# A change to a kernel

A Trainium2 kernel in Tile. Each change is traced through the code before it is run; then its result is given, and at the end why.

## The reference

~~~python
import math
import jax, jax.numpy as jnp
from jax import lax
import numpy as np
D_MODEL = 1024
BATCH = 1
SEQ = 1024
DEPTH = 1
CHUNK = 64
HEAD_DIM = 64
N_HEADS_FOX = 8
N_HEADS_CHUNK = 8
WIDTH_FOX = N_HEADS_FOX * HEAD_DIM
WIDTH_CHUNK = N_HEADS_CHUNK * HEAD_DIM
LEFT_CHUNKS = 8
BAND_CHUNKS = LEFT_CHUNKS + 1
REL_CLIP = 128
Q_BLOCK = 128
D_FF = 2816
CONV_WIDTH = 3
LN_EPS = 1e-5
N_MOD = 6
PROJ_SIZES = (WIDTH_FOX, WIDTH_FOX, WIDTH_FOX, N_HEADS_FOX,
              WIDTH_CHUNK, WIDTH_CHUNK, WIDTH_CHUNK, D_MODEL, D_MODEL)
PROJ_COLS = sum(PROJ_SIZES)
kernel_name = "fox_chunkattn_gated_hybrid_deepnorm_adaln"
def _layer_norm(x, gain=None, bias=None):
    xf = x.astype(jnp.float32)
    mu = jnp.mean(xf, axis=-1, keepdims=True)
    var = jnp.mean(jnp.square(xf - mu), axis=-1, keepdims=True)
    y = (xf - mu) * lax.rsqrt(var + LN_EPS)
    if gain is not None:
        y = y * gain.astype(jnp.float32) + bias.astype(jnp.float32)
    return y.astype(x.dtype)
def _forgetting_attention(q, k, v, f_logit):
    b, s, h, dh = q.shape
    n_blk = s // Q_BLOCK
    log_f = jax.nn.log_sigmoid(f_logit.astype(jnp.float32))
    cum = jnp.cumsum(log_f, axis=1).transpose(0, 2, 1)
    scale = 1.0 / math.sqrt(dh)
    k_pos = jnp.arange(s)
    q_blocks = q.reshape(b, n_blk, Q_BLOCK, h, dh).transpose(1, 0, 2, 3, 4)
    cum_blocks = cum.reshape(b, h, n_blk, Q_BLOCK).transpose(2, 0, 1, 3)
    neg = jnp.finfo(jnp.float32).min
    def block(args):
        qb, cq, i = args
        q_pos = i * Q_BLOCK + jnp.arange(Q_BLOCK)
        logits = jnp.einsum('bqhd,bkhd->bhqk', qb, k).astype(jnp.float32) * scale
        logits = logits + cq[:, :, :, None] - cum[:, :, None, :]
        mask = k_pos[None, :] <= q_pos[:, None]
        logits = jnp.where(mask[None, None], logits, neg)
        p = jax.nn.softmax(logits, axis=-1).astype(v.dtype)
        return jnp.einsum('bhqk,bkhd->bqhd', p, v)
    out = lax.map(block, (q_blocks, cum_blocks, jnp.arange(n_blk)))
    return out.transpose(1, 0, 2, 3, 4).reshape(b, s, h * dh)
def _chunk_band_attention(q, k, v, rel_table):
    b, s, h, dh = q.shape
    n_c = s // CHUNK
    band = BAND_CHUNKS * CHUNK
    qc = q.reshape(b, n_c, CHUNK, h, dh)
    pad = ((0, 0), (LEFT_CHUNKS, 0), (0, 0), (0, 0), (0, 0))
    kp = jnp.pad(k.reshape(b, n_c, CHUNK, h, dh), pad)
    vp = jnp.pad(v.reshape(b, n_c, CHUNK, h, dh), pad)
    band_idx = jnp.arange(n_c)[:, None] + jnp.arange(BAND_CHUNKS)[None, :]
    kb = kp[:, band_idx].reshape(b, n_c, band, h, dh)
    vb = vp[:, band_idx].reshape(b, n_c, band, h, dh)
    valid = jnp.repeat(band_idx >= LEFT_CHUNKS, CHUNK, axis=1)
    q_off = LEFT_CHUNKS * CHUNK + np.arange(CHUNK)
    rel = np.clip(q_off[:, None] - np.arange(band)[None, :], -REL_CLIP, REL_CLIP) + REL_CLIP
    bias = rel_table[:, rel].astype(jnp.float32)
    scale = 1.0 / math.sqrt(dh)
    logits = jnp.einsum('bcqhd,bckhd->bchqk', qc, kb).astype(jnp.float32) * scale
    logits = logits + bias[None, None]
    logits = jnp.where(valid[None, :, None, None, :], logits, jnp.finfo(jnp.float32).min)
    p = jax.nn.softmax(logits, axis=-1).astype(v.dtype)
    out = jnp.einsum('bchqk,bckhd->bcqhd', p, vb)
    return out.reshape(b, s, h * dh)
def _causal_depthwise_conv(u, w, bias):
    s = u.shape[1]
    up = jnp.pad(u, ((0, 0), (CONV_WIDTH - 1, 0), (0, 0)))
    y = bias
    for j in range(CONV_WIDTH):
        y = y + w[j] * up[:, j:j + s]
    return y
def setup_inputs(seed: int = 0) -> dict:
    key = jax.random.key(seed)
    ks = jax.random.split(key, 20)
    beta = (8.0 * DEPTH) ** -0.25
    f32 = jnp.float32
    nrm = lambda k, shape: jax.random.normal(k, shape, f32)
    col_scale = np.concatenate([
        np.ones(2 * WIDTH_FOX), beta * np.ones(WIDTH_FOX), 0.5 * np.ones(N_HEADS_FOX),
        np.ones(2 * WIDTH_CHUNK), beta * np.ones(WIDTH_CHUNK), np.ones(2 * D_MODEL)]).astype(np.float32)
    w_in = nrm(ks[2], (DEPTH, D_MODEL, PROJ_COLS)) * (D_MODEL ** -0.5) * jnp.asarray(col_scale)
    b_f = jnp.linspace(1.0, 5.0, N_HEADS_FOX, dtype=f32)[None, :] + 0.1 * nrm(ks[3], (DEPTH, N_HEADS_FOX))
    rel_bias = 0.5 * nrm(ks[4], (DEPTH, N_HEADS_CHUNK, 2 * REL_CLIP + 1))
    w_br_fox = nrm(ks[5], (DEPTH, WIDTH_FOX, D_MODEL)) * WIDTH_FOX ** -0.5
    w_br_chunk = nrm(ks[6], (DEPTH, WIDTH_CHUNK, D_MODEL)) * WIDTH_CHUNK ** -0.5
    w_out = nrm(ks[7], (DEPTH, D_MODEL, D_MODEL)) * (D_MODEL ** -0.5) * beta
    w_up = nrm(ks[8], (DEPTH, D_MODEL, 2 * D_FF)) * D_MODEL ** -0.5
    conv_w = 0.3 * nrm(ks[9], (DEPTH, CONV_WIDTH, 2 * D_FF)) + jnp.array([0.0, 0.0, 1.0], f32)[None, :, None]
    conv_b = 0.01 * nrm(ks[10], (DEPTH, 2 * D_FF))
    w_down = nrm(ks[11], (DEPTH, D_FF, D_MODEL)) * (D_FF ** -0.5) * beta
    w_ada = 0.2 * nrm(ks[12], (DEPTH, D_MODEL, N_MOD * D_MODEL)) * D_MODEL ** -0.5
    b_ada = 0.01 * nrm(ks[13], (DEPTH, N_MOD * D_MODEL))
    ln1_g = 1.0 + 0.05 * nrm(ks[14], (DEPTH, D_MODEL))
    ln1_b = 0.01 * nrm(ks[15], (DEPTH, D_MODEL))
    ln2_g = 1.0 + 0.05 * nrm(ks[16], (DEPTH, D_MODEL))
    ln2_b = 0.01 * nrm(ks[17], (DEPTH, D_MODEL))
    x = nrm(ks[0], (BATCH, SEQ, D_MODEL))
    c = nrm(ks[1], (BATCH, D_MODEL))
    return {"x": x, "c": c, "w_in": w_in, "b_f": b_f, "rel_bias": rel_bias,
            "w_br_fox": w_br_fox, "w_br_chunk": w_br_chunk, "w_out": w_out,
            "w_up": w_up, "conv_w": conv_w, "conv_b": conv_b, "w_down": w_down,
            "w_ada": w_ada, "b_ada": b_ada, "ln1_g": ln1_g, "ln1_b": ln1_b,
            "ln2_g": ln2_g, "ln2_b": ln2_b}
def reference(x, c, w_in, b_f, rel_bias, w_br_fox, w_br_chunk, w_out, w_up, conv_w,
              conv_b, w_down, w_ada, b_ada, ln1_g, ln1_b, ln2_g, ln2_b):
    alpha = (2.0 * DEPTH) ** 0.25
    b, s, _ = x.shape
    split_points = list(np.cumsum(PROJ_SIZES)[:-1])
    cond = jax.nn.silu(c)
    for l in range(DEPTH):
        mod = cond @ w_ada[l] + b_ada[l]
        sh1, sc1, g1, sh2, sc2, g2 = jnp.split(mod[:, None, :], N_MOD, axis=-1)
        h = _layer_norm(x) * (1.0 + sc1) + sh1
        proj = h @ w_in[l]
        q_a, k_a, v_a, f_a, q_c, k_c, v_c, gate_a, gate_c = jnp.split(proj, split_points, axis=-1)
        heads_a = lambda t: t.reshape(b, s, N_HEADS_FOX, HEAD_DIM)
        heads_c = lambda t: t.reshape(b, s, N_HEADS_CHUNK, HEAD_DIM)
        o_a = _forgetting_attention(heads_a(q_a), heads_a(k_a), heads_a(v_a), f_a + b_f[l])
        o_c = _chunk_band_attention(heads_c(q_c), heads_c(k_c), heads_c(v_c), rel_bias[l])
        merged = (jax.nn.sigmoid(gate_a) * (o_a @ w_br_fox[l])
                  + jax.nn.sigmoid(gate_c) * (o_c @ w_br_chunk[l]))
        mix = merged @ w_out[l]
        x = _layer_norm(alpha * x + (1.0 + g1) * mix, ln1_g[l], ln1_b[l])
        h = _layer_norm(x) * (1.0 + sc2) + sh2
        u = _causal_depthwise_conv(h @ w_up[l], conv_w[l], conv_b[l])
        a, val = jnp.split(u, 2, axis=-1)
        y = (jax.nn.silu(a) * val) @ w_down[l]
        x = _layer_norm(alpha * x + (1.0 + g2) * y, ln2_g[l], ln2_b[l])
    return x
_drawn_inputs = setup_inputs
def setup_inputs(seed=0):
    import zlib
    import numpy as np
    out = dict(_drawn_inputs(seed))
    spreads = {}
    factors = {'rel_bias': 6.987, 'conv_b': 8.0, 'b_ada': 6.538, 'ln1_b': 5.338, 'ln2_b': 5.76}
    for name, (base, spread) in spreads.items():
        noise = np.random.default_rng([zlib.crc32(name.encode()), seed]).standard_normal(out[name].shape)
        drawn = base * np.exp(spread * noise) if base else spread * noise
        out[name] = __import__('jax').numpy.asarray(drawn.astype(out[name].dtype))
    for name, factor in factors.items():
        out[name] = (out[name] * factor).astype(out[name].dtype)
    return out
~~~

## The kernel

This version passes the check below. Parts that the changes do not touch are left out, as marked.

~~~python
# ... lines 1 to 4 stand in the diff
import concourse.bass as bass
import concourse.tile as tile
from concourse import mybir
from concourse._compat import with_exitstack
F32 = mybir.dt.float32
F32R = mybir.dt.float32r
AF = mybir.ActivationFunctionType
ALU = mybir.AluOpType
PSUM = bass.MemoryType.PSUM
DRAM = bass.MemoryType.DRAM
P = 128
S = 1024
D = 1024
NT = S // P
KD = D // P
H = 512
DFF = 2816
NFF = DFF // P
# ... lines 23 to 29 left out
HEAD = 8
EARLY = 3
NPAIR = NFF // 2
FIRST = 4
# ... lines 34 to 36 left out
def body(ctx, tc, a, out):
    nc = tc.nc
    ve, se, pe, po, sy = nc.vector, nc.scalar, nc.tensor, nc.gpsimd, nc.sync
    uid = [0]
    def nm(s):
        uid[0] += 1
        return f"{s}_{uid[0]}"
# ... lines 44 to 48 left out
    dram = ctx.enter_context(tc.tile_pool(name="dram", bufs=1, space=DRAM))
    wp = ctx.enter_context(tc.tile_pool(name="wp", bufs=2))
    edge = ctx.enter_context(tc.tile_pool(name="edge", bufs=1, side="right"))
    po.memset(edge.tile([P, 56], F32, name="edge", tag="edge"), 0.0)
    def ctile(name, shape, src=None, dt=F32):
        t = const.tile(shape, dt, name=name, tag=name)
        if src is not None:
# ... lines 56 to 66 left out
    cond = ctile("cond", [P, KD])
    sums = ctile("sums", [P, 2 * NHEAD * NT])
    se.activation(out=cond, in_=ccol, func=AF.Silu)
    od = dram.tile([2, 8, P, H], F32, name="od", tag="od")
    gd = dram.tile([2, 16, P, H], F32, name="gd", tag="gd")
# ... lines 72 to 76 left out
    td = dram.tile([NPAIR, 4, P, H], F32, name="td", tag="td")
    wd = dram.tile([HEAD, 4, P, H], F32, name="wd", tag="wd")
# ... lines 79 to 81 left out
        st = wp.tile(shape, F32, name=nm("ws"), tag="ws")
        sy.dma_start(out=st, in_=src)
        return st
    def split(st, shape, pool=None):
        n = 2 if pool is None else 1
        hi = (pool or wp).tile(shape, F32R, name=nm("wh"), tag="wh", bufs=n)
        lo = (pool or wp).tile(shape, F32R, name=nm("wl"), tag="wl", bufs=n)
        se.copy(out=hi, in_=st)
        po.tensor_sub(out=lo, in0=st, in1=hi)
        return hi, lo
    def split_w(src, shape, pool=None):
        return split(load_w(src, shape), shape, pool)
    def split_scaled(pool, tag, src, row, dst, eng=None):
        st = pool.tile([P, D], F32, name=nm("ws"), tag=tag, bufs=2 if tag == "ws" else 1)
        sy.dma_start(out=st, in_=src)
        ve.tensor_tensor(out=st, in0=st, in1=row, op=ALU.mult)
        se.copy(out=dst[0], in_=st)
        (eng or po).tensor_sub(out=dst[1], in0=st, in1=dst[0])
        return dst
    def norm_scale(src, n=2, st=None):
        if st is None:
            st = small.tile([P, n, 6], F32, name=nm("st"), tag=f"st{n}", bufs=4 if n == 2 else 1)
            for i in range(n):
                ve.bn_stats(out=st[:, i, :], in_=src[:, i * D // n : (i + 1) * D // n])
# ... lines 106 to 110 left out
        se.activation(out=sd, in_=mv[:, 1:2], func=AF.Sqrt, bias=epst[:, 0:1])
# ... lines 112 to 115 left out
        ve.tensor_scalar(out=t, in0=t, scalar1=-0.5, scalar2=1.5, op0=ALU.mult, op1=ALU.add)
# ... lines 117 to 119 left out
    def normalise(dst, src, on_act=False, st=None):
        mv, r = norm_scale(src, 2, st)
        if on_act:
            b = small.tile([P, 1], F32, name=nm("nb"), tag="nb")
            ve.scalar_tensor_tensor(out=b, in0=mv[:, 0:1], scalar=-1.0, in1=r, op0=ALU.mult, op1=ALU.mult)
            se.activation(out=dst, in_=src, func=AF.Identity, scale=r, bias=b)
        else:
            ve.tensor_scalar(out=dst, in0=src, scalar1=mv[:, 0:1], scalar2=r, op0=ALU.subtract, op1=ALU.mult)
    def ada_src(v, c0, n):
        return a["w_ada"][:, v * D + c0 : v * D + c0 + n].rearrange("(k p) n -> p k n", p=P)
    def ada_acc(acc, k, w):
        if k == 0:
            ve.tensor_scalar_mul(acc, w, cond[:, 0:1])
        else:
            ve.scalar_tensor_tensor(out=acc, in0=w, scalar=cond[:, k : k + 1], in1=acc, op0=ALU.mult, op1=ALU.add)
    def ada_bias(ps, v, c0, n, plus_one):
        sl = slice(v * KD + c0 // P, v * KD + (c0 + n) // P)
        ps = ps[:, 0 : n // P]
        if plus_one:
            ve.scalar_tensor_tensor(out=modc[:, sl], in0=ps, scalar=1.0, in1=bada[:, sl], op0=ALU.add, op1=ALU.add)
        else:
            ve.tensor_tensor(out=modc[:, sl], in0=ps, in1=bada[:, sl], op=ALU.add)
    def ada_sums(ps, acc, n):
        for j in range(n // P):
            pe.matmul(ps[:, j : j + 1], acc[:, j * P : (j + 1) * P], ones[:, 0:1], start=True, stop=True)
# ... lines 145 to 168 stand in the diff
        se.copy(out=row, in_=ps[0:1, 0:n])
    def ada_turn(ps, row, v, c0, n, plus_one):
        for j in range(n // P):
            pe.matmul(ps[:, j : j + 1], row[0:1, j * P : (j + 1) * P], ones[0:1, 0:1], start=True, stop=True)
        ada_bias(ps, v, c0, n, plus_one)
    def spread_row(pool, psp, v, row, scale=1.0):
        for half in range(2):
            ps = psp.tile([P, H], F32, name=nm("psrow"), tag="mm")
            for j in range(4):
                c = pool.tile([P, P], F32, name=nm("gc"), tag="gc", bufs=2)
                sl = v * KD + 4 * half + j
                ve.tensor_scalar_mul(c, ones, modc[:, sl : sl + 1])
                pe.matmul(ps[:, j * P : (j + 1) * P], c, ident, start=True, stop=True)
            se.mul(out=row[:, halves(half)], in_=ps, mul=scale)
            yield
    def transposed(psp, tag, tmpp, tiles, js, dst, sc, sh, lo_engs, hb=2):
        for i, j in enumerate(js):
# ... lines 186 to 189 left out
            se.activation(out=h32, in_=ps, func=AF.Identity, scale=modc[:, sc * KD + j : sc * KD + j + 1],
                          bias=modc[:, sh * KD + j : sh * KD + j + 1])
            hi, lo = dst(j)
# ... lines 193 to 195 left out
        pe.matmul(ps, wh, xh, start=start, stop=False)
        pe.matmul(ps, wh, xl, start=False, stop=False)
        pe.matmul(ps, wl, xh, start=False, stop=stop)
    def halves(half):
        return slice(half * H, (half + 1) * H)
    order = [c for p in zip(range(HEAD), range(HEAD, 2 * HEAD)) for c in p] + list(range(2 * HEAD, NFF))
    h1_cm, h1p = opened(name="h1", bufs=1)
    h1h = [h1p.tile([P, S], F32R, name=f"h1h{k}", tag=f"h1h{k}") for k in range(KD)]
    h1l = [h1p.tile([P, S], F32R, name=f"h1l{k}", tag=f"h1l{k}") for k in range(KD)]
    es = ExitStack()
    pmm = es.enter_context(tc.tile_pool(name="pmm", bufs=3, space=PSUM, reuse_waits="tile"))
# ... lines 207 to 211 left out
    s1_cm, s1 = opened(name="s1", bufs=1, side="right")
    class Stream:
# ... lines 214 to 219 left out
        def load(self):
            if self.pl < len(self.parts) and self.pl - self.ps < 2:
                _, (src, shape) = self.parts[self.pl]
                self.loaded.append((load_w(src, shape), shape))
                self.pl += 1
                return True
            return False
        def split(self):
            if self.loaded and self.live < 2:
                u = self.parts[self.ps][0]
                self.ready.setdefault(u, []).append(split(*self.loaded.pop(0)))
                self.ps += 1
                self.live += 1
                return True
            return False
        def prime(self, u):
            while len(self.ready.get(u, [])) < len(self.units[u].parts):
                if not self.loaded:
                    self.load()
                assert self.split()
        def step(self):
            unit = self.units[self.cur]
            if self.gen is None:
                self.prime(self.cur)
                self.gen = unit.run(self.ready.pop(self.cur, []))
            cost = next(self.gen, None)
            if cost is None:
                self.live -= len(unit.parts)
# ... lines 248 to 256 stand in the diff
                self.step()
    class Unit:
        def __init__(self, parts, run, cost):
            self.parts, self.run, self.cost = parts, run, cost
# ... lines 261 to 266 stand in the diff
            tiles = [ap0.tile([P, 2, NT, P], F32R, name=nm("vs"), tag="vs", bufs=3) for _ in range(2)]
            v_now[br, grp] = tiles
            for t in range(NT):
                ps = pmm.tile([P, H], F32, name=nm("psv"), tag="mm")
                for k in range(KD):
                    wh, wl = ws[k // 4]
# ... lines 273 to 276 left out
                    pe.matmul(ps[:, 0:n], xl, r[0], start=False, stop=k == KD - 1)
# ... lines 278 to 281 left out
                if n == 264:
                    ve.tensor_tensor(out=zf[:, t, :], in0=ps[:, 256:264], in1=bfr[:, t, :], op=ALU.add)
                yield 2.6
        parts = [(a[f"w_v{br}{grp}"][kk], [P, 4, n]) for kk in range(2)]
        return Unit(parts, run, 20.8)
    def run_f(_):
# ... lines 288 to 294 left out
        se.activation(out=na, in_=na, func=AF.Exp)
        se.activation(out=na, in_=na, func=AF.Ln, bias=ones[:, 0:1])
        ve.tensor_sub(out=mn, in0=mn, in1=na)
        ps = pst.tile([P, H], F32, name="psf", tag="t")
# ... lines 299 to 304 left out
        for t in range(1, NT):
            ve.tensor_tensor(out=off[:, t, :], in0=off[:, t - 1, :], in1=tot[:, t - 1, :], op=ALU.add)
        cum = fp.tile([P, NHEAD, NT], F32, name="cum", tag="cum", bufs=1)
        ve.tensor_tensor(out=cum.rearrange("p h t -> p t h"), in0=ps[:, 0:n].rearrange("p (t h) -> p t h", t=NT),
                         in1=off, op=ALU.add)
# ... lines 310 to 312 left out
        se.mul(out=fr, in_=ps3[0:n, 0:P], mul=-1.0 / SCALE)
        sy.dma_start(out=fd, in_=fr)
        yield 1.0
    def qk_tiles(ip, which):
        dst = [ap0.tile([P, S], F32R, name=nm("qm"), tag=("qs", "m1")[which], bufs=4) for _ in range(2)]
        qk.setdefault(ip, []).append(dst)
        return dst
    def qk_half(dst, w, half):
        sl = halves(half)
        ps = pmm.tile([P, H], F32, name=nm("psq"), tag="mm")
        for k in range(KD):
            mm3(ps, w[0][:, k, :], w[1][:, k, :], h1h[k][:, sl], h1l[k][:, sl], k == 0, k == KD - 1)
            if k == 3:
                yield 2.6
        for i in range(2):
            own, other = slice(i * DH, (i + 1) * DH), slice((1 - i) * DH, (2 - i) * DH)
            se.copy(out=dst[i][own, sl], in_=ps[own, :])
            ve.tensor_sub(out=dst[i][other, sl], in0=ps[own, :], in1=dst[i][own, sl])
        yield 2.6
    def unit_qk(ip, *which):
        def run(ws):
            dst = [qk_tiles(ip, w) for w in which]
            for half in range(2):
                for i in range(len(which)):
                    yield from qk_half(dst[i], ws[i], half)
        return Unit([(a["w_qk"][2 * ip + w], [P, KD, P]) for w in which], run, 10.4 * len(which))
    gates = iter([2 * c + b for c in range(KD) for b in range(2)])
    def unit_g():
        gi = next(gates)
        def run(ws):
            wh, wl = ws[0]
            for half in range(2):
                sl = halves(half)
                ps = pmm.tile([P, H], F32, name=nm("psg"), tag="mm")
                for k in range(KD):
                    mm3(ps, wh[:, k, :], wl[:, k, :], h1h[k][:, sl], h1l[k][:, sl], k == 0, k == KD - 1)
                    if k == 3:
# ... lines 350 to 356 stand in the diff
        br, pr = divmod(ip, 4)
        h = 2 * pr + i
        q, m = qk[ip]
        m1 = m[i]
        m2 = ap.tile([P, S], F32R, name=nm("m2"), tag="m2", bufs=2)
        sy.dma_start(out=m2[0:DH, :].bitcast(F32), in_=m1[DH:P, :].bitcast(F32))
        sy.dma_start(out=m2[DH:P, :].bitcast(F32), in_=m1[0:DH, :].bitcast(F32))
# ... lines 364 to 366 left out
        else:
# ... lines 368 to 370 left out
            po.memset(b[0:DH, 576:640], NEG)
            po.memset(b[DH:P, 0:64], NEG)
        return q[i], m1, m2, b, br, h
    def first_block(br, qi):
        return 0 if br == 0 else max(0, qi - 4)
    masks = {}
# ... lines 377 to 383 stand in the diff
    def scores(n_, i):
        (ip, hi_, g), hd = steps[n_], heads[steps[n_][:2]]
        q, m1, m2, bias, br, h = hd
        qi = 2 * g + i
        lo = first_block(br, qi)
        nk = (qi + 1 - lo) * P
        st = ap.tile([P, S], F32, name=nm("s"), tag="s", bufs=3)
# ... lines 391 to 397 left out
        for off, n, used in parts:
            ps = pss.tile([P, H], F32, name=nm("pss"), tag="s")
            qt = q[:, qi * P : (qi + 1) * P]
            ks = slice(lo * P + off, lo * P + off + n)
            pe.matmul(ps[:, 0:n], qt, m1[:, ks], start=True, stop=False)
            pe.matmul(ps[:, 0:n], qt, m2[:, ks], start=False, stop=True)
            if br == 0:
                cut = qi * P - off
                segs = [(0, min(used, cut), bias[:, off : off + min(used, cut)])] if cut > 0 else []
                if cut < used:
                    segs.append((cut, used, masked(n_, i)))
# ... lines 409 to 411 left out
            for s0_, s1_, b in segs:
                mnew = small.tile([P, 1], F32, name=nm("mx"), tag="mx", bufs=8)
                ve.tensor_tensor_reduce(
                    out=st[:, off + s0_ : off + s1_], in0=ps[:, s0_:s1_], in1=b, scale=-SCALE,
                    scalar=BIG if prev is None else prev, op0=ALU.add, op1=ALU.min, accum_out=mnew,
                )
                prev = mnew
        col = (2 * ip + hi_) * NT + qi
        se.activation(out=st[:, 0:nk], in_=st[:, 0:nk], func=AF.Exp, scale=-1.0, bias=prev, accum_out=sums[:, col : col + 1])
        return st[:, 0:nk]
    def inverted(ip):
        n = 4 * NT
        ps = pst.tile([P, H], F32, name=nm("psr"), tag="t")
        pe.transpose(ps[0:n, 0:P], sums[:, 2 * ip * NT : 2 * ip * NT + n], ident)
        rt = ap.tile([n, P], F32, name=nm("rt"), tag="rt", bufs=1)
        ve.reciprocal(out=rt, in_=ps[0:n, 0:P])
        sy.dma_start(out=rd[2 * ip : 2 * ip + 4].rearrange("h (t s) -> (h t) s", t=NT), in_=rt)
# ... lines 429 to 433 left out
    def probs(hd, g, i, st, pt):
# ... lines 435 to 442 left out
        while j <= qi:
# ... lines 444 to 454 left out
    def weighted(hd, g, which, pt, o32):
# ... lines 456 to 458 left out
        ps = pso.tile([P, H], F32, name=nm("pso"), tag="o")
        for j in range(nj):
            for c in range(2):
                pe.matmul(ps[:, 0:256], vs[:, h % 2, j0 + j, :], pt[j // 4][:, c, j % 4, :], start=j == 0 and c == 0,
                          stop=j == nj - 1 and c == 1)
        own, other = slice(which * DH, (which + 1) * DH), slice((1 - which) * DH, (2 - which) * DH)
# ... lines 465 to 507 stand in the diff
        (6, lambda: [unit_qk(7, 0), unit_qk(7, 1), unit_g(), unit_g()]),
        (7, lambda: [unit_qk(2, 0), unit_qk(2, 1), unit_v(0, 1)]),
        (2, lambda: [unit_qk(3, 0), unit_qk(3, 1), unit_g(), unit_g(), unit_g()]),
# ... lines 511 to 518 left out
    xt = [(s1 if t < 4 else s0).tile([P, D], F32, name=f"xt{t}", tag=f"xt{t}") for t in range(NT)]
    W = 256
    def load_x(t):
        sy.dma_start(out=xt[t], in_=a["x"][t * P : (t + 1) * P, :])
    aw = {}
    def load_ada(v, c):
        aw[v, c] = s1.tile([P, KD, W], F32, name=nm("wa"), tag=f"wa{v}", bufs=3)
        sy.dma_start(out=aw[v, c], in_=ada_src(v, c * W, W))
    def small_ps():
        return pss.tile([P, H], F32, name=nm("psada"), tag="s")
    def first_turned(q, js):
        transposed(pst, "t", s0, xt[4 * q : 4 * q + 4], js, lambda j: (h1h[j][:, halves(q)], h1l[j][:, halves(q)]),
# ... lines 531 to 533 left out
    for c in range(4):
        for v in (0, 1):
            load_ada(v, c)
        if c == 0:
            stream.load()
            stream.load()
# ... lines 540 to 542 left out
    stream.split()
    stream.split()
# ... lines 545 to 549 left out
    for c in range(4):
        row = None
        if c < ROWS:
            row = s1.tile([1, W], F32, name=nm("row"), tag="row", bufs=2)
            ada_row(small_ps(), row, aw[0, c], W)
        for v in (0, 1):
            if v or row is None:
                acc = s1.tile([P, W], F32, name=nm("acc"), tag=f"acc{v}", bufs=1)
                for k in range(KD):
                    ada_acc(acc, k, aw[v, c][:, k, :])
                ada_fold(small_ps(), acc, v, c * W, W, v == 1)
        if row is not None:
# ... lines 562 to 564 left out
    for kk in range(2):
# ... lines 566 to 568 left out
        se.copy(out=hi, in_=v_raw[kk])
        po.tensor_sub(out=lo, in0=v_raw[kk], in1=hi)
        v_ws.append((hi, lo))
    s1_cm.__exit__(None, None, None)
    ap0 = es.enter_context(tc.tile_pool(name="attn0", bufs=4, reuse_waits="tile"))
# ... lines 574 to 576 left out
    for _ in range(4):
        next(v_gen)
    for t in range(4, NT):
        normalise(xt[t], xt[t], True)
    first_turned(1, range(KD))
    s0_cm.__exit__(None, None, None)
    stream.finish(1)
    for _ in v_gen:
        pass
# ... lines 586 to 588 left out
    steps = [(ip, i, g) for ip, _ in plan for i in range(2) for g in range(4)]
    heads = {}
    def ensure(n):
        if n < len(steps):
            ip, i, _ = steps[n]
            if (ip, i) not in heads:
                heads[ip, i] = prep(ip, i)
    def cost_of(n):
        ip, _, g = steps[n]
        return 0.62 * pv_span(ip // 4, g)[1]
    ensure(0)
# ... lines 600 to 608 stand in the diff
        main = sum(cost_of(n) for n in range(8 * u, 8 * u + 8))
        spent = passed = 0.0
        for n in range(8 * u, 8 * u + 8):
            ip, i, g = steps[n]
            hd = heads[ip, i]
            pt = pv_tiles(ip // 4, g)
            for qt in range(2):
                if n + 1 < len(steps):
                    nip, ni, ng = steps[n + 1]
                    if (nip, ni) not in heads:
                        while (nip not in qk or len(qk[nip]) < 2 or stream.cur <= done + 1) and nip != ip:
                            spent += stream.step()
                        ensure(n + 1)
                    sts[n + 1, qt] = scores(n + 1, qt)
                probs(hd, g, qt, sts.pop((n, qt)), pt)
# ... lines 624 to 637 stand in the diff
            if g == 1:
                m = n + 3
                if m < len(steps):
                    nip = steps[m][0]
                    if nip == ip or (nip in qk and len(qk[nip]) == 2 and stream.cur >= done + 2):
                        ensure(m)
        stream.finish(upto)
        done = upto
# ... lines 646 to 653 stand in the diff
    se.dma_start(out=convp, in_=a["conv_p"])
    g1row = g1p.tile([P, D], F32, name="g1row", tag="g1row")
    o_cm, op_ = opened(name="o", bufs=1, side="right")
    def load_o(half, pool, tag, bufs, rpool, rtag):
        os_ = {}
        for i in (4, 6, 2, 0):
            st = pool.tile([P, 2, H], F32, name=nm("ost"), tag=tag, bufs=bufs)
            sy.dma_start(out=st, in_=od[half, i : i + 2].rearrange("b p s -> p b s"))
            rt = rpool.tile([P, 2, H], F32, name=nm("ort"), tag=rtag, bufs=4)
            for h in range(2):
                row = rd.rearrange("(p h) s -> h p s", h=2)[h, i : i + 2, halves(half)]
# ... lines 665 to 668 left out
            se.copy(out=hi, in_=st)
            ve.tensor_sub(out=lo, in0=st, in1=hi)
            for b in range(2):
                os_[i + b] = (hi[:, b, :], lo[:, b, :])
# ... lines 673 to 678 stand in the diff
        return [[pool.tile([P, H], F32R, name=f"{name}{c}{k}", tag=f"{name}{c}{k}") for c in range(2)] for k in range(4)]
    ha_cm, hap = opened(name="ha", bufs=1)
    h_11, h_21 = operands(hap, "ha"), operands(hap, "hb")
    mxp = ctx.enter_context(tc.tile_pool(name="mxp", bufs=6, space=PSUM, reuse_waits="tile"))
# ... lines 683 to 686 left out
    raws = {}
    def raw(c, b, pool, tag, eng=sy):
        if (c, b) not in raws:
            st = pool.tile([P, KD, P], F32, name=nm("ws"), tag=tag, bufs=2)
# ... lines 691 to 702 stand in the diff
            t = tmp.tile([P, 4, P], F32, name=nm("wt"), tag="ht", bufs=2 if tmp is mxb else 4)
            eng.tensor_tensor(out=t, in0=x, in1=y, op=op)
            x = t
        se.copy(out=w[:, 0], in_=x)
        lo.tensor_sub(out=w[:, 1], in0=x, in1=w[:, 0])
        return w
    def product(w, h, ps=None):
        on = ps is not None
        if not on:
            ps = mxp.tile([P, H], F32, name=nm("psu"), tag="mm")
# ... lines 713 to 717 left out
    def head_slot(shape, dt):
        tag = ("wh", "wl")[next(slots) % 2]
        return wp.tile(shape, dt, name=nm(tag), tag=tag)
    readied = []
    def ready(c):
        if c < HEAD:
            w11, w12 = raw(c, 0, wp, "ws")
            raws.clear()
            lo = ve if c >= EARLY else po
            readied.append((operand(head_slot, mxb, w11, lo=lo), operand(head_slot, mxb, w12, lo=lo)))
    def head(c):
        w11, w12 = readied.pop(0)
        p1 = None
        for i in range(2):
            ps = product((w11, w12)[i], (h_11, h_21)[i])
# ... lines 733 to 739 left out
            else:
                ve.tensor_tensor(out=t, in0=ps, in1=p1, op=ALU.add)
            se.dma_start(out=md[c, i], in_=t)
        ready(c + 2)
    if True:
        def merge(half, os_, beside):
            ms = []
            held = {}
            def branch(c, b):
                if c not in held:
                    sg = mx.tile([P, 2, H], F32, name=nm("sgl"), tag="sgl", bufs=2)
                    sy.dma_start(out=sg, in_=gd[half, 2 * c : 2 * c + 2].rearrange("b p s -> p b s"))
                    held[c] = (split_w(a["w_br"][c], [P, KD, P], mx if c % 3 == 2 else None), sg)
                (bh, bl), sg = held[c]
# ... lines 754 to 758 left out
            for c in range(KD):
                branch(c, 1)
                branch(c, 0)
                sg = held.pop(c)[1]
# ... lines 763 to 771 left out
        def mix(half, ms, beside, wide=None):
# ... lines 773 to 776 left out
            def add(t, k, w):
# ... lines 778 to 784 left out
            late = []
# ... lines 786 to 837 left out
        def put(dst, x, y=None, op=None, e=(ve, ve, po), pool=mxb, n=2):
# ... lines 839 to 842 left out
            (e[1].copy if e[1] is se else e[1].tensor_copy)(out=dst[0], in_=x)
            e[2].tensor_sub(out=dst[1], in0=x, in1=dst[0])
            return x
        def turned_0(tiles):
            for j in range(4):
# ... lines 848 to 851 left out
                put(h_21[j], y, e=(None, ve, po))
        def turned_1(tiles):
            for j in range(4):
# ... lines 855 to 859 left out
                t1 = put(h_t1[j], x, h11, ALU.subtract, (ve, se, po), th, 6)
                t2 = put(h_t2[j], y, t1, ALU.subtract, (ve, se, po), th, 6)
                put(h_t3[j], y, x, ALU.subtract, (po, se, ve), th, 6)
                put(h_t4[j], h21, t2, ALU.subtract, (ve, se, ve), th, 6)
        beside = iter(chain((None,) * 5, spread_row(mxb, mxp, 2, g1row, 0.5)))
        m0 = merge(0, o0, beside)
        o1 = load_o(1, wp, "ws", 2, mx, "xr")
        l1g = mx.tile([P, D], F32, name="l1g", tag="l1g", bufs=1)
        l1b = mx.tile([P, D], F32, name="l1b", tag="l1b", bufs=1)
        sy.dma_start(out=l1g, in_=a["ln1_g"].partition_broadcast(P))
        sy.dma_start(out=l1b, in_=a["ln1_b"].partition_broadcast(P))
        ps0 = mix(0, m0, iter(()))
        x0, x1 = [], []
        beside = norms(0, residual(0, ps0), x0)
        m1 = merge(1, o1, beside)
        for _ in beside:
            pass
# ... lines 877 to 882 left out
        beside = norms(1, residual(1, ps1), x1)
        for c in range(EARLY):
            head(c)
        for _ in beside:
            pass
    mx_cm.__exit__(None, None, None)
    wide_cm.__exit__(None, None, None)
    yp_cm, yp = opened(name="yp", bufs=3, side="right")
    hb_cm, hbp = opened(name="hb", bufs=1, side="right")
# ... lines 892 to 898 stand in the diff
        head(c)
        next(beside, None)
    for _ in beside:
        pass
# ... lines 903 to 907 left out
    def slot(shape, dt):
        i = next(slots) % 9
        if i in (0, 5):
            return wp.tile(shape, dt, name=nm("wh"), tag="wh")
        if i in (1, 6):
            return wp.tile(shape, dt, name=nm("wl"), tag="wl")
# ... lines 914 to 916 left out
    for i in range(2):
        for b in range(2):
            po.memset(us[i][b][:, 0:2], 0.0)
    turns = cycle(us)
    def conv(c, b, y, u):
        cp = convp[:, 2 * c + b, :]
        ps = cvp.tile([P, S], F32, name=nm("pcv"), tag="cv")
        se.activation(out=ps, in_=u[b][:, 2 : S + 2], func=AF.Identity, scale=cp[:, 2:3], bias=cp[:, 3:4])
        for d in (1, 2):
            ve.scalar_tensor_tensor(out=ps, in0=u[b][:, 2 - d : S + 2 - d], scalar=cp[:, 2 - d : 3 - d], in1=ps,
                                    op0=ALU.mult, op1=ALU.add)
# ... lines 928 to 932 left out
    def stored(eng=sy):
# ... lines 934 to 937 left out
        i = order.index(c) // 2
        a11, a21 = [y0[:, halves(h)] for h in range(2)]
        a12, a22 = [y1[:, halves(h)] for h in range(2)]
        s2, s3, s4 = [yp.tile([P, H], F32, name=nm("sc"), tag="mc", bufs=3) for _ in range(3)]
        ve.tensor_tensor(out=s3, in0=a11, in1=a21, op=ALU.subtract)
        ve.tensor_tensor(out=a21, in0=a21, in1=a22, op=ALU.add)
        ve.tensor_tensor(out=s2, in0=a21, in1=a11, op=ALU.subtract)
        ve.tensor_tensor(out=s4, in0=a12, in1=s2, op=ALU.subtract)
        eng.dma_start(out=yd[i, 0], in_=y0)
        eng.dma_start(out=yd[i, 1], in_=y1)
        for j, x in enumerate((s2, s3, s4)):
            eng.dma_start(out=sd[i, j], in_=x)
    raws.update({(order[0], 0): start[0], (order[1], 1): start[1]})
    def add(out, x, y):
        ve.tensor_tensor(out=out, in0=x, in1=y, op=ALU.add)
    class Block:
        def __init__(self, c):
# ... lines 955 to 962 stand in the diff
                self.w21, self.w22 = raw(c, 1, hbp, "fs")
                self.w11, self.w12 = raw(c, 0, wp, "ws")
            self.u = next(turns)
            (self.ua0, self.ua1), (self.uv0, self.uv1) = [(t[:, 2 : H + 2], t[:, H + 2 : S + 2]) for t in self.u]
# ... lines 967 to 970 left out
        def first(self):
            if self.early:
                self.main = product(operand(slot, ff, self.s2), h_t2)
                add(self.ua1, self.main, self.p1)
                yield
                self.side = product(operand(slot, ff, self.s1), h_t1)
                add(self.uv1, self.side, self.p1)
                yield
                return
            self.main = product(operand(slot, ff, self.w11), h_11)
            se.copy(out=self.ua0, in_=self.main)
            yield
            s1 = ff.tile([P, 4, P], F32, name=nm("s1"), tag="ht", bufs=4)
            ve.tensor_tensor(out=s1, in0=self.w21, in1=self.w22, op=ALU.add)
            self.s2 = ff.tile([P, 4, P], F32, name=nm("s2"), tag="ht", bufs=4)
            ve.tensor_tensor(out=self.s2, in0=s1, in1=self.w11, op=ALU.subtract)
            self.side = product(operand(slot, ff, s1), h_t1)
            se.copy(out=self.uv1, in_=self.side)
            yield
            product(operand(slot, ff, self.s2), h_t2, self.main)
            se.copy(out=self.ua1, in_=self.main)
            yield
        def third(self):
            w = operand(slot, ff, self.w3) if self.early else operand(slot, ff, self.w12, self.s2, ALU.subtract)
            product(w, h_22, self.side)
            add(self.ua1, self.side, self.ua1)
        def seventh(self):
            w = operand(slot, ff, self.w7) if self.early else operand(slot, ff, self.w11, self.w21, ALU.subtract)
            product(w, h_t3, self.main)
            add(self.uv1, self.main, self.uv1)
        def second(self):
            if self.early:
                self.seventh()
                yield
                self.third()
                yield
            else:
                self.third()
                yield
                self.seventh()
                yield
                m2 = product(operand(slot, ff, self.w12), h_21)
                add(self.ua0, m2, self.ua0)
# ... lines 1014 to 1022 left out
            pending.append((self.c, y))
            yield
    rest = iter(())
    for c in order:
# ... lines 1027 to 1029 left out
        while todo:
            todo = [g for g in todo if next(g, todo) is not todo]
        rest = blk.second()
    for _ in rest:
        pass
    cv_cm.__exit__(None, None, None)
    mxt_cm, mxt = opened(name="mxt2", bufs=2, space=PSUM)
    k0, k1 = order[0::2], order[1::2]
    products = "P1 P5 P6 P3 P2 P7 P4".split()
    def a_src(p, i):
        return {"P1": yd[i, 0, :, halves(0)], "P5": yd[i, 0, :, halves(1)], "P2": yd[i, 1, :, halves(0)],
                "P4": yd[i, 1, :, halves(1)], "P6": sd[i, 0], "P7": sd[i, 1], "P3": sd[i, 2]}[p]
    def b_src(i, r, c):
        return a["w_down"][(k0, k1)[r][i]][:, halves(c)]
    def parted(w, st):
        se.copy(out=w[:, 0], in_=st)
# ... lines 1046 to 1048 left out
        sy.dma_start(out=st, in_=src)
        return st
    def down(ps, t, w, start, stop=False, on=False):
        g, d = w
        ts = slice(t * P, (t + 1) * P)
# ... lines 1054 to 1056 left out
    bank_a = [mxp.tile([P, H], F32, name=nm("psd"), tag="mm") for _ in range(4)]
    bank_b = [mxp.tile([P, H], F32, name=nm("psd"), tag="mm") for _ in range(2)]
    bank_b += [mxt.tile([P, H], F32, name=nm("psd"), tag="tt") for _ in range(2)]
    firsts = []
    for i in range(FIRST):
        g = parted(slot([P, 2, H], F32R), loaded(hbp.tile([P, H], F32, name=nm("gs"), tag="fs", bufs=2), a_src("P1", i)))
        d = parted(slot([P, 2, H], F32R), loaded(wp.tile([P, H], F32, name=nm("ws"), tag="ws"), b_src(i, 0, 0)))
        firsts.append((g, d))
    for i in range(FIRST):
        for t in range(4):
            down(bank_a, t, firsts[i], i == 0)
    hb_cm.__exit__(None, None, None)
    fu_cm.__exit__(None, None, None)
    ff_cm.__exit__(None, None, None)
# ... lines 1071 to 1077 stand in the diff
        def kept(name, ps):
            tiles = []
            for t in range(4):
                x = dn.tile([P, H], F32, name=nm(name), tag=f"{name}{t}", bufs=1)
                se.copy(out=x, in_=ps[t])
                tiles.append(x)
            return tiles
        def residual_2(y, n, x):
            ns = halves(n)
            ve.tensor_tensor(out=x, in0=x, in1=g2row[:, ns], op=ALU.mult)
            ve.scalar_tensor_tensor(out=y[:, ns], in0=y[:, ns], scalar=ALPHA, in1=x, op0=ALU.mult, op1=ALU.add)
        def finish(t, y, st=None):
            if t < NT - 2:
                normalise(y, y, True, st)
                ve.tensor_tensor(out=y, in0=y, in1=l2g, op=ALU.mult)
                ve.tensor_tensor(out=y, in0=y, in1=l2b, op=ALU.add)
            else:
                mv, r = norm_scale(y, 2, st)
                for n in range(2):
                    ns = halves(n)
                    ve.scalar_tensor_tensor(out=y[:, ns], in0=y[:, ns], scalar=mv[:, 0:1], in1=l2g[:, ns], op0=ALU.subtract, op1=ALU.mult)
                    ve.scalar_tensor_tensor(out=y[:, ns], in0=y[:, ns], scalar=r, in1=l2b[:, ns], op0=ALU.mult, op1=ALU.add)
# ... lines 1100 to 1102 left out
        stats = [dn.tile([P, 2, 6], F32, name=nm("st"), tag="st", bufs=8) for _ in range(NT)]
        ys = []
        later = []
        def part(t, n, x):
            residual_2(ys[t], n, x)
            ve.bn_stats(out=stats[t][:, n, :], in_=ys[t][:, halves(n)])
        for p in products:
            ps = bank_b if p in ("P5", "P3", "P2") else bank_a
            fresh = p in ("P1", "P5", "P2")
            steps = range(FIRST if p == "P1" else 0, NPAIR)
            last = LAST if p == "P4" else 1
            for i in steps[:-last]:
                if p == "P1" and i == NPAIR - 4:
                    stored(po)
# ... lines 1117 to 1119 left out
                if later:
                    later.pop(0)()
            ws = []
            for i in steps[-last:]:
                ws.append(pair(p, i))
                if later:
                    later.pop(0)()
            if p == "P5":
                l2g = dn.tile([P, D], F32, name="l2g", tag="l2g", bufs=1)
# ... lines 1129 to 1131 left out
                for t in range(NT):
                    ys.append(loaded(dn.tile([P, D], F32, name=nm("yt"), tag="yt", bufs=8), xd[t]))
# ... lines 1134 to 1165 left out
def layout(inputs):
# ... lines 1167 to 1173 left out
    cols = []
# ... lines 1175 to 1220 left out
~~~

## The check

Each version is built for the chip and then run in the instruction-level simulator with its race detector on. The run must end, and the outputs must be finite and agree with the reference within bounds. A version can fail by a data race, a semaphore race, a deadlock, NaN or inf, wrong values, a read of memory that it has not written, or a refusal by the build. The simulator fills memory that was never written with NaN and refuses most reads of bytes that still belong to an earlier tile. Tile gives a tile its slot at its first write; tiles of one tag take their slots in the order in which the code first writes them, while other ready work may be reordered; a deadlock over slots is found when the kernel is built. The race detector takes semaphore waits and drains, with what follows from them, as order. Queue order serves between TensorE's matmuls and transposes, except in the row-tile case below; on another engine it does not order a compute instruction's write after an earlier compute instruction's read, whatever the distance. It also counts as data races, when nothing orders them, two engines on one PSUM bank and 32-partition quadrant, reads included; two matmuls from different row tiles of one tiling mode into one bank and quadrant; and two Pool instructions in which different Q7 cores both read or both write the same 16 partitions, the cores being counted from each operand's start partition. A wait on an engine's compute instruction covers its earlier compute instructions. Most reads of SBUF or PSUM bytes last written under another tensor's name are refused, padding included.

## Change 1, to the kernel above

~~~diff
--- before.py
+++ after.py
@@ -1,4 +1,5 @@
 import math
+from functools import partial
 from itertools import chain, count, cycle
 from contextlib import ExitStack
 import numpy as np
@@ -145,24 +146,6 @@
     def ada_fold(ps, acc, v, c0, n, plus_one):
         ada_sums(ps, acc, n)
         ada_bias(ps, v, c0, n, plus_one)
-    def ada_late(v, half, pieces, accs, psum):
-        acc = None
-        ws = []
-        for k in range(KD + 1):
-            if k < KD:
-                ws.append(pieces())
-                sy.dma_start(out=ws[k], in_=ada_src(v, half * H, H)[:, k : k + 1, :])
-            if k > 0:
-                acc = acc or accs()
-                w = ws[k - 1][:, 0, :]
-                se.mul(out=acc if k == 1 else w, in_=w, mul=cond[:, k - 1 : k])
-                if k > 1:
-                    po.tensor_tensor(out=acc, in0=acc, in1=w, op=ALU.add)
-            yield
-        ps = psum()
-        ada_sums(ps, acc, H)
-        yield
-        ada_bias(ps, v, half * H, H, v != 3)
     def ada_row(ps, row, w, n):
         for k in range(KD):
             pe.matmul(ps[0:1, 0:n], cond[:, k : k + 1], w[:, k, :], start=k == 0, stop=k == KD - 1)
@@ -248,9 +231,10 @@
                 self.gen = None
                 self.cur += 1
                 cost = 0.0
+                self.load()
             else:
+                self.load()
                 self.split()
-            self.load()
             return cost
         def finish(self, upto):
             while self.cur < upto:
@@ -261,6 +245,10 @@
     zf = const.tile([P, NT, NHEAD], F32, name="zf", tag="zf")
     v_now = {}
     qk = {}
+    stores = []
+    def begun():
+        while stores:
+            stores.pop(0)()
     def unit_v(br, grp):
         n = 264 if (br, grp) == (1, 0) else 256
         def run(ws):
@@ -350,7 +338,7 @@
                         yield 2.6
                 sg = ap0.tile([P, H], F32, name=nm("sg"), tag="sg", bufs=2)
                 se.activation(out=sg, in_=ps, func=AF.Tanh, scale=0.5)
-                sy.dma_start(out=gd[half, gi], in_=sg)
+                stores.append(partial(sy.dma_start, out=gd[half, gi], in_=sg))
                 yield 2.6
         return Unit([(a["w_g"][gi], [P, KD, P])], run, 10.4)
     def prep(ip, i):
@@ -377,7 +365,7 @@
     def masked(n, i):
         (ip, hi, g), qi = steps[n], 2 * steps[n][2] + i
         if ip < 4 and (n, i) not in masks:
-            fm = ap.tile([P, P], F32, name=nm("fm"), tag="fm", bufs=3)
+            fm = ap.tile([P, P], F32, name=nm("fm"), tag="fm", bufs=5)
             po.tensor_tensor(out=fm, in0=heads[ip, hi][3][:, qi * P : (qi + 1) * P], in1=cmask, op=ALU.add)
             masks[n, i] = fm
         return masks.get((n, i))
@@ -465,43 +453,59 @@
         tmp = ap.tile([P, 256], F32, name=nm("ot"), tag="ot", bufs=1)
         se.copy(out=tmp[own, :], in_=ps[other, 0:256])
         ve.tensor_tensor(out=o32[own, g % 2 * 256 : (g % 2 + 1) * 256], in0=ps[own, 0:256], in1=tmp[own, :], op=ALU.add)
-    def mod(v, half):
-        return ada_late(
-            v, half, lambda: ap.tile([P, 1, H], F32, name=nm("wa"), tag="wa", bufs=2),
-            lambda: ap.tile([P, H], F32, name=nm("acc"), tag="acc", bufs=1),
-            lambda: pmm.tile([P, H], F32, name=nm("psada"), tag="mm"),
-        )
+    def late_modulation():
+        pieces = [(v, half, k) for v in (2, 4, 3, 5) for half in range(2) for k in range(KD)]
+        ws = {}
+        def load(n):
+            if n < len(pieces):
+                v, half, k = pieces[n]
+                ws[n] = ap.tile([P, 1, H], F32, name=nm("wa"), tag="wa", bufs=2)
+                sy.dma_start(out=ws[n], in_=ada_src(v, half * H, H)[:, k : k + 1, :])
+        load(0)
+        yield
+        load(1)
+        yield
+        yield
+        for n, (v, half, k) in enumerate(pieces):
+            w = ws.pop(n)[:, 0, :]
+            if k == 0:
+                acc = ap.tile([P, H], F32, name=nm("acc"), tag="acc", bufs=1)
+                se.mul(out=acc, in_=w, mul=cond[:, 0:1])
+            else:
+                se.mul(out=w, in_=w, mul=cond[:, k : k + 1])
+                po.tensor_tensor(out=acc, in0=acc, in1=w, op=ALU.add)
+            yield
+            load(n + 2)
+            if k == KD - 1:
+                ps = pmm.tile([P, H], F32, name=nm("psada"), tag="mm")
+                ada_sums(ps, acc, H)
+                yield
+                ada_bias(ps, v, half * H, H, v != 3)
+            yield
+    def four(steps, srcs, dst):
+        x = ap.tile([P, 4, H], F32, name=nm("dr"), tag="dr", bufs=1)
+        for r in range(2):
+            sy.dma_start(out=x[:, 2 * r : 2 * r + 2, :], in_=srcs[r])
+        yield
+        yield
+        yield
+        for n, (o, p, q, op) in enumerate(steps):
+            po.tensor_tensor(out=x[:, o, :], in0=x[:, p, :], in1=x[:, q, :], op=op)
+            if n:
+                yield
+        sy.dma_start(out=dst.rearrange("j p n -> p j n"), in_=x)
+        yield
+        yield
     def down_sums():
+        sub = ALU.subtract
         for i in range(NPAIR):
-            rows = [ap.tile([P, D], F32, name=nm("dr"), tag=f"dr{r}", bufs=1) for r in range(2)]
-            for r in range(2):
-                sy.dma_start(out=rows[r], in_=a["w_down"][order[2 * i + r]])
-            yield
-            (b11, b12), (b21, b22) = [[w[:, halves(n)] for n in range(2)] for w in rows]
-            t1, t3 = [ap.tile([P, H], F32, name=nm("dt"), tag=f"dt{r}", bufs=1) for r in range(2)]
-            for j, (dst, x, y) in enumerate(((t1, b12, b11), (t3, b22, b12), (b22, b22, t1), (b21, b21, b22))):
-                po.tensor_sub(out=dst, in0=x, in1=y)
-                yield
-                if j != 2:
-                    sy.dma_start(out=td[i, (0, 2, 1, 3)[j]], in_=dst)
-                    if j == 3:
-                        sy.dma_start(out=td[i, 1], in_=b22)
+            srcs = [a["w_down"][order[2 * i + r]].rearrange("p (j n) -> p j n", j=2) for r in range(2)]
+            yield from four(((0, 1, 0, sub), (1, 3, 1, sub), (3, 3, 0, sub), (2, 2, 3, sub)), srcs, td[i])
     def up_sums():
+        sub = ALU.subtract
         for c in range(HEAD):
-            cols = [ap.tile([P, D], F32, name=nm("dr"), tag=f"dr{b}", bufs=1) for b in range(2)]
-            for b in range(2):
-                sy.dma_start(out=cols[b].rearrange("p (k n) -> p k n", k=KD), in_=a["w_up"][2 * c + b])
-            yield
-            (w11, w12), (w21, w22) = [[w[:, halves(n)] for n in range(2)] for w in cols]
-            s1, s2 = [ap.tile([P, H], F32, name=nm("dt"), tag=f"dt{r}", bufs=1) for r in range(2)]
-            for j, (dst, x, y, op) in enumerate(((s1, w21, w22, ALU.add), (s2, s1, w11, ALU.subtract),
-                                                 (w11, w11, w21, ALU.subtract), (w12, w12, s2, ALU.subtract))):
-                po.tensor_tensor(out=dst, in0=x, in1=y, op=op)
-                yield
-                if j in (0, 3):
-                    sy.dma_start(out=wd[c, j], in_=dst)
-            sy.dma_start(out=wd[c, 1], in_=s2)
-            sy.dma_start(out=wd[c, 2], in_=w11)
+            srcs = [a["w_up"][2 * c + b].rearrange("p (j k) n -> p j (k n)", j=2) for b in range(2)]
+            yield from four(((3, 2, 3, ALU.add), (2, 0, 2, sub), (0, 3, 0, sub), (1, 1, 0, sub)), srcs, wd[c])
     plan = [
         (4, lambda: [unit_qk(5, 0), unit_qk(5, 1), unit_g(), unit_g()]),
         (5, lambda: [unit_qk(6, 0), unit_qk(6, 1), unit_v(1, 1)]),
@@ -600,9 +604,8 @@
     sts = {(0, i): scores(0, i) for i in range(2)}
     o_now = {}
     done = len(first_units)
-    beside = chain(*(mod(v, half) for v in (2, 4, 3, 5) for half in range(2)))
+    beside = late_modulation()
     aside = chain(up_sums(), down_sums())
-    ticks = 0
     for u, (ip, _) in enumerate(plan):
         upto = done + len(groups[u])
         fill = sum(x.cost for x in groups[u])
@@ -624,14 +627,14 @@
                 passed += 0.5 * cost_of(n)
                 while stream.cur < upto and spent * main < passed * fill:
                     spent += stream.step()
-                    ticks += 1
-                    if ticks % 2 or next(beside, aside) is aside:
-                        next(aside, None)
+                    begun()
+                    next(beside, None)
+                    next(aside, None)
             if g % 2 == 0 and i == 0:
                 o_now[ip, g // 2] = ap.tile([P, H], F32, name=nm("o32"), tag="o32", bufs=2)
             weighted(hd, g, i, pt, o_now[ip, g // 2])
             if i == 1 and g % 2 == 1:
-                sy.dma_start(out=od[g // 2, ip], in_=o_now.pop((ip, g // 2)))
+                stores.append(partial(sy.dma_start, out=od[g // 2, ip], in_=o_now.pop((ip, g // 2))))
             if n + 2 < len(steps) and steps[n + 2][:2] in heads:
                 for qt in range(2):
                     masked(n + 2, qt)
@@ -646,8 +649,9 @@
         qk.pop(ip)
         if u % 2:
             inverted(ip - 1)
+    begun()
     for _ in chain(beside, aside):
-        pass
+        print("late")
     ap_cm.__exit__(None, None, None)
     g1_cm, g1p = opened(name="g1", bufs=1, side="right")
     convp = g1p.tile([P, 2 * NFF, 4], F32, name="convp", tag="convp")
@@ -673,6 +677,7 @@
         return os_
     o0 = load_o(0, ap0, "qs", 4, ap0, "m1")
     stream.finish(len(stream.units))
+    begun()
     es.close()
     h1_cm.__exit__(None, None, None)
     def operands(pool, name):
@@ -691,12 +696,12 @@
             eng.dma_start(out=st, in_=a["w_up"][2 * c + b])
             raws[c, b] = [st[:, 0:4, :], st[:, 4:8, :]]
         return raws[c, b]
-    def summed(c, j, pool, tag):
-        if (c, j) not in raws:
+    def summed(c, sl, pool, tag):
+        if (c, sl.start) not in raws:
             st = pool.tile([P, 2, H], F32, name=nm("ws"), tag=tag, bufs=2)
-            sy.dma_start(out=st, in_=wd[c, j : j + 2].rearrange("j p n -> p j n"))
-            raws[c, j] = [st[:, i, :].rearrange("p (k n) -> p k n", k=4) for i in range(2)]
-        return raws[c, j]
+            sy.dma_start(out=st, in_=wd[c, sl].rearrange("j p n -> p j n"))
+            raws[c, sl.start] = [st[:, i, :].rearrange("p (k n) -> p k n", k=4) for i in range(2)]
+        return raws[c, sl.start]
     def operand(slot, tmp, x, y=None, op=None, eng=ve, lo=po):
         w = slot([P, 2, 4, P], F32R)
         if y is not None:
@@ -892,7 +897,7 @@
     h_22, h_t1, h_t2, h_t3, h_t4 = [operands(hbp, f"hc{i}") for i in range(5)]
     th_cm, th = opened(name="th", bufs=2)
     turned_1(x1)
-    start = summed(order[0], 0, hbp, "fs"), raw(order[1], 1, hbp, "fs")
+    start = summed(order[0], slice(0, 4, 3), hbp, "fs"), raw(order[1], 1, hbp, "fs")
     g2row = g1p.tile([P, D], F32, name="g2row", tag="g1row")
     beside = spread_row(th, mxp, 5, g2row)
     for c in range(EARLY, HEAD):
@@ -955,8 +960,8 @@
             self.c = c
             self.early = c < HEAD
             if self.early:
-                self.s1, self.s2 = summed(c, 0, hbp, "fs")
-                self.w7, self.w3 = summed(c, 2, wp, "ws")
+                self.s2, self.s1 = summed(c, slice(0, 4, 3), hbp, "fs")
+                self.w3, self.w7 = summed(c, slice(1, 3), wp, "ws")
                 self.w22 = ff.tile([P, 4, P], F32, name=nm("s0"), tag="ht", bufs=4)
                 sy.dma_start(out=self.w22, in_=a["w_up"][2 * c + 1][:, 4:8, :])
             else:
@@ -1071,7 +1076,7 @@
     ha_cm.__exit__(None, None, None)
     with tc.tile_pool(name="dn", bufs=2, reuse_waits="tile") as dn:
         def pair(p, i):
-            srcs = (a_src(p, i), td[i, "P5 P6 P7 P4".split().index(p)] if p in ("P5", "P6", "P7", "P4") else
+            srcs = (a_src(p, i), td[i, "P5 P7 P4 P6".split().index(p)] if p in ("P5", "P6", "P7", "P4") else
                     b_src(i, *{"P1": (0, 0), "P3": (1, 1), "P2": (1, 0)}[p]))
             return [parted(dn.tile([P, 2, H], F32R, name=nm("op"), tag="op", bufs=20),
                            loaded(dn.tile([P, H], F32, name=nm("rw"), tag="rw", bufs=9), src)) for src in srcs]
~~~

### Trace

1. The diff, hunk by hunk.
- Import of `partial`.
- `ada_late` goes.
- `Stream.step`: `load` runs before `split`, and also when a unit ends (tags `ws`, `wh`, `wl`).
- New list `stores` and `begun()`.
- The `gd` store of `sg` is deferred.
- `fm` bufs go from 3 to 5.
- `late_modulation` replaces `mod` (tags `wa`, `acc`, one `mm` bank).
- `four` replaces the bodies of `down_sums` and `up_sums` (one tag `dr`, [P,4,512]; `dr0`, `dr1`, `dt0`, `dt1` go). The row order in `td` and `wd` changes.
- The tick loop advances both generators each time. The `od` store is deferred. Leftover work prints "late". Two further `begun()` calls appear.
- `summed` takes a slice and keys on `sl.start`. `start`, `Block` and `pair` follow the new order.

2. `Stream.step`. Is a third `ws` ever loaded before the first is split? `load` requires `self.pl - self.ps < 2`. With pl=2, ps=0 the load is refused, then split gives ps=1; the next step loads (pl=3), so #3 is traced after the split of #1. With live=2, split refuses and pl-ps stays at 2 or less. In `prime`, parts are split in order, so any later part already ready means the current unit is complete. With 0 or 1 of its parts ready, live is below 2 and `assert self.split()` holds. When a unit ends, `live` drops before the load, as before. The limits are unchanged.

3. Deferred `sg` store. `partial(sy.dma_start, out=gd[half, gi], in_=sg)` binds its values at once, so a later `sg` cannot be picked up. In the tick loop, `begun()` follows each step. In the `ensure` loop and in `finish`, several steps may pass without it; suppose a third `sg` write were traced before the first `sg` is stored. Is that a cycle? The release of sg#1 needs store #1, and store #1 needs only the Tanh that wrote sg#1. It depends on nothing that sg#3 produces, and `gd[half, gi]` is a distinct region each time. The store is ready work on another queue, so it may be ordered ahead of the waiting write. No cycle forms.
Lifetime: `sg` lies in `ap0`, closed by `es.close()`. Directly before that stand `stream.finish(len(stream.units))` and `begun()`, so every gate store is traced with the pool open. The reader of `gd` is `merge`, which comes later.

4. Deferred `od` store. `o_now.pop` runs when the partial is built. `o32` has bufs=2: a head pair uses tiles for g=0 and g=2, completed at i=1, g=1 and g=3. The next ip's i=0, g=0 tile needs the first one's store. That store depends only on `weighted`'s Vector writes, so again no cycle. Last trip: after the final g=3 the store sits in `stores`. The `begun()` ahead of `ap_cm.__exit__` issues it, and `load_o(0, ...)`, the first printed reader of `od`, is traced after. A DMA reading DRAM that an earlier DMA wrote needs the earlier one's completion, as the Trainium skill's DMA page says. The write is traced first, so Tile sees the read-after-write and places the wait.

5. `late_modulation`. There are 64 pieces. Load(0) and load(1) take both `wa` slots. Trip n=0: `se.mul(out=acc, ...)` reads wa#0, then load(2), whose slot is released by a read already traced. Trip n=1: mul in place, the Pool add reads w, then load(3). Trip n=7: the add, load(9), `ada_sums` reads acc, yield, `ada_bias`. Trip n=8: a new `acc` in the single slot; its writer waits for the eight column matmul reads (four matmuls, in fact: 512/128), all traced at n=7. Trip n=63: load(65) falls outside and does nothing; `v=5, half=1` is biased.
Correction of the count: four matmuls, columns 0 to 3, each start and stop, into a [P,512] bank; nothing accumulates across them, so the clearing of written-bits on a start leaves the finished data alone.
`ps` is held over one yield while the stream takes `mm` tiles. There are 3 banks, and `ada_bias` depends only on those matmuls, so its bank frees without the stream's help. `plus_one` is `v != 3`, as before. `cond[:, k : k + 1]` pairs with slice k of `ada_src`, which matches. If pieces remain at the end, the `chain` loop traces them with `ap` and `pmm` still open; `print` adds nothing to the build. `modc` for v=2 is next used by `spread_row`, after that.

6. `four` for down. x0=b11, x1=b12, x2=b21, x3=b22. Steps: x0=b12-b11 (t1). x1=b22-b12 (t3), with x3 still original and x1 read before it is overwritten element for element. x3=b22-t1. x2=b21-x3. Formerly td held 0=t1, 1=b22-t1, 2=t3, 3=b21-(b22-t1), for P5, P6, P7, P4. Now 0=P5, 1=P7, 2=P4, 3=P6, and `"P5 P7 P4 P6"` matches.

7. `four` for up. x0=w11, x1=w12, x2=w21, x3=w22. x3=w21+w22 (s1). x2=w11-w21 (w7), after s1 has read w21. x0=x3-x0=s1-w11 (s2), after w7 has read w11. x1=w12-s2 (w3). So wd is s2, w3, w7, s1. `slice(0, 4, 3)` names 0 and 3, hence `self.s2, self.s1`. `slice(1, 3)` names w3, w7, hence `self.w3, self.w7`. The non-early branch confirms them: third is w12-s2, seventh is w11-w21.

8. Are the accesses legal? The two loads fill x[:,0:2] and x[:,2:4], so all four rows are written before any read. The SBUF side keeps partitions in dim 0; `"j p n -> p j n"` acts on DRAM only, respecting the DMA page's rule. The `w_up` view "p (j k) n -> p j (k n)" merges adjacent dims into 512 contiguous elements. Pool operands are all SBUF from partition 0, so each Q7 core keeps its own partitions. The single `dr` slot is refilled after a store traced before it. The stepped DRAM slice has count 2 if slicing is numpy-like, giving [P,2,512] for `st`.

9. Key collision in `raws`? `raw` uses (c,0),(c,1); `summed` formerly (c,0),(c,2), now (c,0),(c,1). For early c, the only printed `raw` is `raw(c, 0, ...)` in `ready`, followed by `raws.clear()`. `start` inserts (0,0) and (8,1), and later `ready` calls (c=5,6,7) clear them. The update restores (0,0)=[s2,s1] and (8,1). Block(0) finds (0,0) and misses (0,1), so it loads w3/w7. Block(8) is not early and finds its raw half. No c uses both functions in the blocks. Lines 1014 to 1022 are left out.

10. Space in `ap`: 12 KiB goes (two 4 KiB, two 2 KiB), 8 KiB comes, and `fm` adds 1 KiB. That shrinks by 3 KiB. Extra `fm` slots only loosen waits.

11. Weighing. No fault was met. The riskiest new accesses are the deferred stores, closed by the two `begun()` calls before `ap_cm.__exit__` and `es.close()`, and the permuted `wd`/`td` rows, closed by the matching unpack in `Block` and the string in `pair`. The stepped slice of `wd` is a small builder risk. The forecast is a pass.

Verdict before the run: it passes the check (chance of passing: 86 in 100).

### Result

The version passed the check.

## Why change 1 passed

A near version produced NaN or inf:

~~~text
NonfiniteError: gd_88 has 65536 nan elements, 50%
~~~

From that version to this one:

~~~diff
--- before.py
+++ after.py
@@ -247,4 +247,7 @@
     qk = {}
     stores = []
+    def begun():
+        while stores:
+            stores.pop(0)()
     def unit_v(br, grp):
         n = 264 if (br, grp) == (1, 0) else 256
@@ -487,7 +490,8 @@
         yield
         yield
-        for o, p, q, op in steps:
+        for n, (o, p, q, op) in enumerate(steps):
             po.tensor_tensor(out=x[:, o, :], in0=x[:, p, :], in1=x[:, q, :], op=op)
-            yield
+            if n:
+                yield
         sy.dma_start(out=dst.rearrange("j p n -> p j n"), in_=x)
         yield
@@ -624,7 +628,5 @@
                 while stream.cur < upto and spent * main < passed * fill:
                     spent += stream.step()
-                    for begin in stores[:]:
-                        begin()
-                        stores.remove(begin)
+                    begun()
                     next(beside, None)
                     next(aside, None)
@@ -648,6 +650,5 @@
         if u % 2:
             inverted(ip - 1)
-    for begin in stores:
-        begin()
+    begun()
     for _ in chain(beside, aside):
         print("late")
@@ -677,4 +678,5 @@
     o0 = load_o(0, ap0, "qs", 4, ap0, "m1")
     stream.finish(len(stream.units))
+    begun()
     es.close()
     h1_cm.__exit__(None, None, None)
~~~

The place most likely to break is the last gate store. `unit_g` no longer issues its DMA; it appends `partial(sy.dma_start, out=gd[half, gi], in_=sg)` to `stores`, and nothing reaches `gd` until the list is emptied. After the plan loop the list is emptied once, but `stream.finish(len(stream.units))` comes later and can still run gate units. The `begun()` between that call and `es.close()` issues what they appended, while `ap0`, which holds `sg`, is open and before `merge` reads `gd`.

The near version lacks that call. Its message fits: `merge` loads `gd[half, 2 * c : 2 * c + 2]`, 2 × 128 × 512 = 131072 elements, and 65536 of them, one [P, H] block, are NaN. One of the two gate blocks was never stored. The message names the tensor `gd_88`, not the missing store. The near version calls every store still listed after the plan loop, so the missing one was appended later, and the only later stream call printed is the last `stream.finish`.

The deciding rule comes from the code and the checker: a deferred call has no effect until it is called, and DRAM never written reads as NaN. The new row orders of `wd` and `td` also hold, since each reader's indices were changed to match.

On a chip. No chip run of this version is shown, and a pass in the simulator leaves that open.

The trace in hindsight. The forecast was right. Step 3 decided it: it names `stream.finish(len(stream.units))` followed by `begun()` before `es.close()`, the very line the near version lacks, and step 11 ranks the deferred stores, with the permuted `wd`/`td` rows, as the riskiest accesses. Recounted: 64 pieces; four `ada_sums` matmuls, as step 5 itself corrects; `ap` loses 12 KiB and gains 9; keys (0,0) and (8,1). The pass settles the doubt over the stepped slice of `wd`, and that delaying the `sg` and `o32` stores closes no cycle when built. Step 9 notes lines left out in `Block`; its key argument rests on the printed calls.

To carry over. When a DMA store is turned into a deferred call on a list, check that the list is emptied after the last code that can append to it, before the source pool closes and before the first reader of the destination.
